# A change to a kernel

A Trainium2 kernel in raw Bass. Each change is traced through the code before it is run; then its result is given, and at the end why.

## The inputs

From the reference program:

~~~python
D_MODEL = 1024
BATCH = 1
SEQ = 512
DEPTH = 1
EPS = 1e-6
A_GROUPS = 8
A_GROUP_DIM = D_MODEL // A_GROUPS
A_WIDTH = A_GROUPS * A_GROUP_DIM
CHUNK = 128
B_HEADS = 8
B_HEAD_DIM = D_MODEL // 16
B_V_DIM = 2 * B_HEAD_DIM
QK_WIDTH = B_HEADS * 2 * B_HEAD_DIM
B_WIDTH = B_HEADS * B_V_DIM
Q_BLOCK = 128
IN_COLS = 2 * A_WIDTH + 2 * QK_WIDTH + B_WIDTH
N_GROUPS = 4
EXPERTS_PER_GROUP = 8
N_EXPERTS = N_GROUPS * EXPERTS_PER_GROUP
TOP_K = 2
D_EXPERT = D_MODEL // 4
MOE_BLOCK = 128
CHUNK_2 = 64
SB_BLOCK = 128
DN_HEADS = 4
DN_DK = 128
DN_DV = 128
DN_CONV = 4
SB_HEADS = 8
SB_DH = 64
DN_WIDTH = DN_HEADS * DN_DV
SB_WIDTH = SB_HEADS * SB_DH
N_BRANCH = 2
A_QKV1 = 2 * DN_HEADS * DN_DK + DN_WIDTH
A_Z1 = A_QKV1 + DN_WIDTH
A_B1 = A_Z1 + DN_HEADS
A_A1 = A_B1 + DN_HEADS
B_QKV1 = A_A1 + 3 * SB_WIDTH
B_Z1 = B_QKV1 + SB_WIDTH
G1 = B_Z1 + N_BRANCH * D_MODEL
PROJ_WIDTH = G1
_drawn_inputs = setup_inputs
def setup_inputs(seed=0):
    out = dict(first_inputs(seed))
    for name, value in second_inputs(seed + 1).items():
        if name != "x":
            out[name + "_2"] = value
    return out
def setup_inputs(seed=0):
    import zlib
    import numpy as np
    out = dict(_drawn_inputs(seed))
    spreads = {}
    factors = {'v_norm_g': 3.841,
     'b_s': 3.051,
     'q_norm_g': 4.395,
     'k_norm_g': 2.943,
     'lambda_k1': 5.281,
     'lambda_q2': 5.657,
     'sub_norm_g': 4.047,
     'b_gate': 3.865,
     'b_rg': 6.009,
     'b_re': 4.889,
     'norm_gain_2': 5.877,
     'b_gate_2': 8.0,
     'dn_out_gain_2': 8.0,
     'sb_q_gain_2': 8.0,
     'sb_k_gain_2': 8.0}
    for name, (base, spread) in spreads.items():
        noise = np.random.default_rng([zlib.crc32(name.encode()), seed]).standard_normal(out[name].shape)
        drawn = base * np.exp(spread * noise) if base else spread * noise
        out[name] = __import__('jax').numpy.asarray(drawn.astype(out[name].dtype))
    for name, factor in factors.items():
        out[name] = (out[name] * factor).astype(out[name].dtype)
    return out
~~~

## The kernel

This version passes the check below. Parts that the changes do not touch are left out, as marked.

~~~python
import collections
from contextlib import ExitStack
import concourse.bass as bass
import concourse.mybir as mybir
F32 = mybir.dt.float32
# ... lines 6 to 11 stand in the diff
MUL, ADD, SUB, MAX, MIN = ALU.mult, ALU.add, ALU.subtract, ALU.max, ALU.min
P = 128
BANKS = 8
BANK = 512
EPS = 1e-6
NEG = -1.0e30
class Signal:
    def __init__(self, sem, step=1):
        self.sem, self.step, self.count, self.at, self.counting = sem, step, 0, {}, True
    def mark(self, *event):
        self.count += self.step
        if event:
            assert self.counting or self.at[event] >= self.count, event
            if self.counting:
                self.at[event] = self.count
        return self.sem, self.step
    def also(self, *event):
        if self.counting:
            self.at[event] = self.count
    def now(self):
        return self.sem, self.count
    def __getitem__(self, event):
        event = event if isinstance(event, tuple) else (event,)
        return self.sem, self.at.get(event, 0) if self.counting else self.at[event]
# ... lines 36 to 38 left out
    def wait_ge(self, sem, value):
        if value > self.past.get(sem.name, 0):
            self.past[sem.name] = value
            self.e.wait_ge(sem, value)
class Counting:
    def matmul(self, *a, **k):
        return self
    transpose = activation = preload_act_table_set = matmul
    tensor_tensor = tensor_scalar = scalar_tensor_tensor = tensor_copy = tensor_reduce = reciprocal = matmul
    memset = affine_select = iota = dma_start = indirect_dma_start = wait_ge = then_inc = If = matmul
# ... lines 49 to 54 left out
class Banks:
    def __init__(self):
        self.of = {}
        self.begin()
    def begin(self):
        self.full, self.inside, self.before = collections.deque(range(BANKS)), [None] * BANKS, {}
    def take(self, key):
        b = self.full.popleft()
        self.before[key], self.inside[b], self.of[key] = self.inside[b], key, b
    def filled(self, key):
        self.full.append(self.of[key])
def build(nc, x, norm1_g, w_in, v_norm_g, w_s, b_s, q_norm_g, k_norm_g, lambda_q1, lambda_k1,
# ... lines 67 to 70 left out
    sem = lambda name: ctx.enter_context(nc.semaphore(name))
    sb = lambda name, shape, dt=F32: ctx.enter_context(nc.sbuf_tensor(name, shape, dt))
    SEQ, D = x.shape[1], x.shape[2]
    NT = SEQ // P
    KD = D // P
    HB = 4
    UNIT = 2048
# ... lines 78 to 81 left out
    NG, NE = w_rg.shape[2], w_re.shape[2]
# ... lines 83 to 85 left out
    CAP = 64
    EXTRA = (SEQ * TOPK) // (CAP + 1)
    PAIRS = NE // 2
# ... lines 89 to 91 left out
    SBH, SBD = 8, sb_q_gain_2.shape[1]
    TAPS = conv_w_2.shape[1]
    LEAD = TAPS - 1
    LEVELS = 6
    NB = 2 * DH
    N16 = NT * DH
    NH = DH * DK
    xn_dram = nc.dram_tensor("xn_scratch", [SEQ, D], F32, kind="Internal").ap()
    gate_dram = nc.dram_tensor("gate_scratch", [KD, P, SEQ], F32, kind="Internal").ap()
    x2_dram = nc.dram_tensor("x2_scratch", [SEQ, D], F32, kind="Internal").ap()
    NR, NS = 3, 2
    raw = sb("raw", [P, NR, UNIT])
    with nc.sbuf_tensor("w_plain", [P, 2 * NS, UNIT], F32) as w_plain:
        pass
    whi = sb("whi", [P, NS, UNIT], F32R)
    wlo = sb("wlo", [P, NS, UNIT], F32R)
    with nc.sbuf_tensor("h_plain", [P, 4, UNIT], F32) as h_plain:
        pass
    hthi = sb("hthi", [P, KD, SEQ], F32R)
    htlo = sb("htlo", [P, KD, SEQ], F32R)
    with nc.sbuf_tensor("y_plain", [P, 2, KD, SEQ], F32) as y_plain:
        pass
    yhi = sb("yhi", [P, KD, SEQ], F32R)
    ylo = sb("ylo", [P, KD, SEQ], F32R)
    m_all = sb("merged", [P, KD * SEQ])
    W = sb("work", [P, 4, UNIT])
    T = sb("scratch", [P, 5632])
    C = sb("consts", [P, 1536])
    SM = sb("smalls", [P, 2360])
    SI = sb("small_ints", [P, 192], I32)
# ... lines 122 to 127 stand in the diff
        return ap.unsqueeze(len(ap.shape)).broadcast_to(shape)
    def as_f32(ap):
        return ap.bitcast(F32)
    def tiles(ap):
        return ap.rearrange("p (i n) -> p i n", i=NT)
    def heads(ap):
# ... lines 134 to 140 left out
    def piece(whole, at, limit, shape):
# ... lines 142 to 144 left out
        a = whole[:, at[0]:at[0] + n]
        at[0] += n
        assert at[0] <= limit, at
# ... lines 148 to 152 left out
    ident, ones, upper, vcols = const(P), const(P), const(P), const(P)
    level = [const(P) for _ in range(LEVELS)]
# ... lines 155 to 157 left out
    def column(name, ap, n):
        at = v_at[0]
# ... lines 160 to 162 left out
    for name, ap, n in (
# ... lines 164 to 170 left out
        at = column(name, ap, n)
        column_loads.append((vrows[at:at + n, :], ap))
    for name, g in (("q1", q_norm_g), ("k1", k_norm_g), ("q2", sb_q_gain_2), ("k2", sb_k_gain_2)):
        at = column(name, g, 1)
# ... lines 175 to 177 left out
    g1, gv, bg, g2, g3, bg2 = (columns[n] for n in ("g1", "gv", "bg", "g2", "g3", "bg2"))
# ... lines 179 to 314 left out
    pe, ve, ac, po = (Signal(sem(f"{n}_done")) for n in ("tensor", "vector", "scalar", "pool"))
# ... lines 316 to 329 left out
    bank = Banks()
    def inside(*key):
        return PS[:, bank.of[key] if not pe.counting else 0, :]
    def emptied(key):
        done = ("out", *(key or ()))
        return ve[done] if done in ve.at else ac[done] if done in ac.at else (pe.sem, 0)
# ... lines 336 to 380 left out
    NAT = tiles(W[:, 0:3, :].rearrange("p a n -> p (a n)"))
    UB = T[:, 1024:1024 + 2 * (SEQ + 4)].rearrange("p (u n) -> p u n", u=2)
    SGB = T[:, 2560:2560 + 2 * SEQ].rearrange("p (u n) -> p u n", u=2)
    CV = W[:, 3, :].rearrange("p (c n) -> p c n", c=HB)
    bat = T[0:NB, 3584:3584 + SEQ]
    ZA = m_all[:, 0:UNIT].rearrange("p (c n) -> p c n", c=HB)
    ZB = m_all[:, UNIT:2 * UNIT].rearrange("p (c n) -> p c n", c=HB)
    places = [T[:, n * BANK:(n + 1) * BANK] for n in range(11)]
# ... lines 389 to 396 left out
    beside_nat = {"qb": raw[:, 1, :], "kb": raw[:, 2, :]}
    PAUSE = 5
    spread = lambda a, i: bc(by_tile(a, i), [P, DH, DK])
    each = lambda a: a.unsqueeze(1).broadcast_to([P, DH, P])
    O = NAT[:, :, 2 * NH:3 * NH]
    sq_out = T[:, 0:UNIT]
    tmp2 = T[:, UNIT:UNIT + 2 * BANK].rearrange("p (u n) -> p u n", u=2)
    SQ2 = T[:, 0:UNIT]
# ... lines 405 to 419 stand in the diff
        def fresh(*key):
            bank.take(key)
            on.wait_ge(*emptied(bank.before[key]))
            return PS[:, bank.of[key], :]
        def turn(o, i):
            n = i.shape[0]
            return e.transpose(o, i, ident[0:n, 0:n])
# ... lines 427 to 430 left out
        def normalise_by_tile(tag):
            on.wait_ge(*po["ident"])
            for k in range(KD):
                bank.take((tag, k))
            for i in range(NT):
                on.wait_ge(*(ve[tag, "xs", i] if i < NT - 1 else ac[tag, "xs", i]))
                for k in range(KD):
                    if i == 0:
                        on.wait_ge(*emptied(bank.before[tag, k]))
                    m = turn(PS[:, bank.of[tag, k], i * P:i * P + P], xs[:, i, k * P:k * P + P])
# ... lines 441 to 451 left out
        def router(i):
            of = slice(i * (NG + NE), (i + 1) * (NG + NE))
# ... lines 454 to 463 left out
        def part(name, b, kh, turned, hi, lo, ready=None, by_k=None):
# ... lines 465 to 467 left out
            for c in range(HB):
# ... lines 469 to 472 left out
                for k in range(HB):
# ... lines 474 to 477 left out
                    if kh == 0 and k == 0:
                        on.wait_ge(*emptied(bank.before[key]))
# ... lines 480 to 495 left out
        def product(name, b, turned, hi, lo, ready=None, by_k=None, first=0):
# ... lines 497 to 499 left out
        def natural_in_steps(name, b, ready):
# ... lines 501 to 503 left out
            for c0 in range(0, HB, 2):
                for c in (c0, c0 + 1):
                    bank.take((name, b, c))
                for kh in range(n):
                    for c in (c0, c0 + 1):
                        cols, key = slice(c * P, c * P + P), (name, b, c)
                        wh, wl = parts[kh]
                        for k in range(HB):
# ... lines 512 to 514 left out
                            if kk == 0:
                                on.wait_ge(*emptied(bank.before[key]))
# ... lines 517 to 526 left out
        on.wait_ge(*po["ident"])
        ps = fresh("vectors")
        e.transpose(ps[:, 0:P], vrows[:, :], ident).then_inc(*pe.mark("vectors"))
# ... lines 530 to 532 left out
        for b in range(2):
            product("va", b, False, hthi, htlo, by_k=lambda k: ve["out", "n1", k])
            if b == 0:
                on.wait_ge(*po["spatial"])
# ... lines 537 to 653 left out
        ps = fresh("biases")
# ... lines 655 to 658 left out
        for _ in part("wo", 1, 0, False, hthi, htlo, by_k=merged):
# ... lines 660 to 673 left out
        ps = fresh("rank")
# ... lines 675 to 677 left out
        e.matmul(rp, upper, both5, start=True, stop=False, skip_group_check=True)
# ... lines 679 to 683 left out
        ps = fresh("info")
# ... lines 685 to 689 left out
        ps = fresh("info weights")
# ... lines 691 to 703 left out
        def up(m, a):
# ... lines 705 to 711 left out
            for k in range(KD):
                for x in range(2):
                    rows_ = slice(x * CAP, x * CAP + CAP)
# ... lines 715 to 726 left out
        def down(m):
            u, j = m % 2, unit["down", m][0]
            w = [raw_place(j + x).rearrange("p (k n) -> p k n", k=2) for x in range(2)]
            for half in range(2):
# ... lines 731 to 735 left out
                for k in range(2):
                    for x in range(2):
                        rows_ = slice(x * CAP, x * CAP + CAP)
# ... lines 739 to 802 left out
        ps = fresh("ba")
# ... lines 804 to 808 left out
        ps = fresh("dta")
# ... lines 810 to 812 left out
        for _ in part("za", 0, 0, True, hthi, htlo, h_ready):
            pass
        ps = fresh("bat")
# ... lines 816 to 821 left out
        for _ in part("za", 0, 1, True, hthi, htlo, h_ready):
            pass
        ps = fresh("sums")
# ... lines 825 to 836 left out
        for _ in part("zb", 0, 0, True, hthi, htlo, h_ready):
# ... lines 838 to 863 left out
        def delta_tile(i):
            kT_, kbT, _, qdT, _, dec, MT, TI, TT, qkT, nwT, GR = sets[i % 2]
# ... lines 866 to 896 left out
            for c in range(2):
                R = slice(64 * c, 64 * c + 64)
# ... lines 899 to 917 left out
                m.then_inc(*pe.mark(("qS", c), i))
# ... lines 919 to 939 left out
        for n, _ in enumerate(part("zb", 0, 1, True, hthi, htlo, h_ready)):
# ... lines 941 to 949 left out
        for _ in beside:
# ... lines 951 to 959 left out
        def product_around(name, b, hi, lo, ready, early):
            j0, n = unit[name, b]
            for c in range(HB):
                bank.take((name, b, c))
            for kh in range(2):
                j = j0 + kh
                wh, wl = halves(j)
                for c in range(HB):
# ... lines 968 to 970 left out
                    if kh == 0:
                        on.wait_ge(*emptied(bank.before[key]))
                    for k in range(HB):
                        kk, cols = kh * HB + k, slice(c * P, c * P + P)
                        m = passes(PS[:, bank.of[key], :], hi[:, kk, cols], lo[:, kk, cols], wh[:, k, :],
                                   wl[:, k, :], kk == 0, kk == KD - 1)
                    if kh:
                        m.then_inc(*pe.mark(*key))
                        bank.filled(key)
                    elif c == HB - 1:
                        m.then_inc(*pe.mark("unit", j))
                if kh == 0:
                    early()
            pe.also("unit", j)
# ... lines 985 to 1042 stand in the diff
            product("u2a", b, True, yhi[:, 0:4, :], ylo[:, 0:4, :], by_k=lambda k: ve["ya2", k])
        for b in range(2):
            product("g2b", b, True, hthi, htlo, h_ready)
        for b in range(2):
            product("u2b", b, True, yhi[:, 4:8, :], ylo[:, 4:8, :], by_k=lambda k: ve["yb2", k])
        for b in range(2):
            product("out", b, False, hthi, htlo, by_k=lambda k: ve["merged2", k])
    def vector(e):
        on = Waits(e)
        tt, ts, stt = e.tensor_tensor, e.tensor_scalar, e.scalar_tensor_tensor
        t_at[0] = TEMPORARIES
        next_unit = [0]
        def settle():
            on.wait_ge(*ve.now())
        def red(o, a, op, neg=False):
            return e.tensor_reduce(o, a, AX_X, op, negate=neg)
        def split():
            j = next_unit[0]
            next_unit[0] += 1
            hi, lo = split_place(j)
            on.wait_ge(*ac["hi", j])
            tt(lo, raw_place(j), as_f32(hi), SUB).then_inc(*ve.mark("lo", j))
        def mean_square(tag, n, count):
            ts(rms_tmp[:, 0:n], stat[tag][0], 1.0 / count, EPS, MUL, ADD).then_inc(*ve.mark("mean", tag))
# ... lines 1067 to 1069 left out
        def inverse_root(tag, n):
            v, _, y, h = (rms_tmp[:, i * 32:i * 32 + n] for i in range(4))
            r = stat[tag][1]
            on.wait_ge(*ac["root", tag])
            stt(h, y, -0.5, y, MUL, MUL).then_inc(*ve.mark())
# ... lines 1075 to 1077 left out
            stt(r, h, 1.5, y, ADD, MUL).then_inc(*ve.mark())
            return r
        def normalise(tag, gains, before=()):
# ... lines 1081 to 1085 left out
            for i in range(NT - 1):
                ts(xs[:, i, :], s[:, i, :], r[:, i:i + 1], None, MUL).then_inc(*ve.mark(tag, "xs", i))
# ... lines 1088 to 1090 left out
            for k in range(KD):
                on.wait_ge(*ac["hi", tag, k])
# ... lines 1093 to 1110 left out
        on.wait_ge(*ac["ba hi"])
        tt(wbal, wba, as_f32(wbah), SUB).then_inc(*ve.mark("ba split"))
        for b in range(2):
# ... lines 1114 to 1126 left out
            for g in range(4):
# ... lines 1128 to 1133 left out
                stt(tiles(tmp), tiles(inside("z", gg)), gv[:, gg:gg + 1],
                    bsb[:, gg * P:gg * P + P].unsqueeze(1).broadcast_to([P, NT, P]), MUL, ADD).then_inc(
# ... lines 1136 to 1139 left out
                on.wait_ge(*ac["ya hi", gg])
                tt(ylo[:, gg, :], tmp, as_f32(yhi[:, gg, :]), SUB).then_inc(*ve.mark("ya", gg))
# ... lines 1142 to 1151 left out
        ts(lam3[0:1, :], lam3[0:1, :], -LAM_INIT, None, ADD).then_inc(*ve.mark("lam"))
        def gains_and_distances():
            on.wait_ge(*pe["nlam"])
            e.tensor_copy(nlam, inside("nlam")[:, 0:1]).then_inc(*ve.mark("out", "nlam"))
            ts(sg8, sg, 1.0 - LAM_INIT, None, MUL).then_inc(*ve.mark())
            for n, a in (("q1", gq8["q1"]), ("q2", gq8["q2"])):
                ts(a, columns[n], HD ** -0.5, None, MUL).then_inc(*ve.mark("gains"))
            on.wait_ge(*po["iota"])
# ... lines 1160 to 1434 left out
        for n in range(2):
            of = slice(n * NT, (n + 1) * NT)
# ... lines 1437 to 1575 left out
        for n in range(2):
            part, tag = NAT[:, :, n * NH:(n + 1) * NH], f"len{n}"
# ... lines 1578 to 1616 left out
        def delta_tile(i):
            kT_, kbT, _, qdT, _, dec, MT, TI, TT, qkT, nwT, GR = sets[i % 2]
# ... lines 1619 to 1635 left out
            for l in range(1, LEVELS):
                if l < LEVELS - 1:
                    on.wait_ge(*pe[("Q", l), i])
                    tt(BT, MT, each(level[l + 1]), MUL).then_inc(*ve.mark("BT", i, l + 1))
# ... lines 1640 to 1657 left out
            for c in range(2):
                R = slice(64 * c, 64 * c + 64)
                on.wait_ge(*pe[("wS", c), i])
                if c:
                    on.wait_ge(*pe[("qS", 0), i])
                elif i:
                    on.wait_ge(*pe[("qS", 1), i - 1])
                settle()
                tt(vn[R], u_[R], heads(inside(("wS", c), i))[R], ADD).then_inc(*ve.mark("out", ("wS", c), i))
# ... lines 1667 to 1669 left out
                on.wait_ge(*pe[("qS", c), i])
# ... lines 1671 to 1688 left out
        def beside_steps():
            for name in ("qb", "kb"):
# ... lines 1691 to 1706 left out
                tt(d, d, bc(r, [P, 32, SBD]), MUL).then_inc(*ve.mark(name, 0, "normed"))
# ... lines 1708 to 1727 left out
        for _ in beside:
# ... lines 1729 to 1739 left out
        for h in range(DH):
# ... lines 1741 to 1743 left out
            stt(tmp2[:, h % 2, :], inside("ya2", h), dng, ZA[:, h, :], MUL, MUL).then_inc(*ve.mark("out", "ya2", h))
            on.wait_ge(*ac["ya2 hi", h])
            tt(ylo[:, h, :], tmp2[:, h % 2, :], as_f32(yhi[:, h, :]), SUB).then_inc(*ve.mark("ya2", h))
        ve.also("delta out")
        split()
        on.wait_ge(*pe["turned", "kb", 0, HB - 1])
# ... lines 1750 to 1781 stand in the diff
            split()
        for b in range(2):
            split()
            for c in range(HB):
                k = b * HB + c
                on.wait_ge(*pe["u2a", b, c])
                on.wait_ge(*ac["out", "g2a", 1, HB - 1])
# ... lines 1789 to 1794 left out
        for b in range(2):
            for _ in range(2):
                if next_unit[0] < UNITS:
                    split()
            for c in range(HB):
                cols = slice(b * BANK, b * BANK + BANK)
# ... lines 1801 to 1804 left out
    def scalar(e):
        on = Waits(e)
        next_unit, table = [0], [None]
        def settle():
            on.wait_ge(*ac.now())
# ... lines 1810 to 1814 left out
        def act(o, i, f, bias=0.0, scale=1.0, accum_out=None):
            need = {ACT.Exp: LOGS, ACT.Ln: LOGS, ACT.Sigmoid: "sigmoid_and_others"}.get(f)
            if need:
                use(need)
            if accum_out is None:
                return e.activation(o, i, f, bias=bias, scale=scale)
            return e.activation(o, i, f, bias=bias, scale=scale, accum_out=accum_out)
        def split():
            j = next_unit[0]
            next_unit[0] += 1
            hi, _ = split_place(j)
            on.wait_ge(*raw_got[raw_slot[j]][j])
            if split_prior[j] is not None:
                on.wait_ge(*pe["unit", split_prior[j]])
            act(hi, raw_place(j), ACT.Copy).then_inc(*ac.mark("hi", j))
        def root(tag, n):
            v, l, y, _ = (rms_tmp[:, i * 32:i * 32 + n] for i in range(4))
            on.wait_ge(*ve["mean", tag])
            act(l, v, ACT.Ln).then_inc(*ac.mark())
            settle()
            act(y, l, ACT.Exp, scale=-0.5).then_inc(*ac.mark("root", tag))
        def normalise(tag, gains, ready, before=()):
# ... lines 1837 to 1846 left out
            act(xs[:, NT - 1, :], s[:, NT - 1, :], ACT.Copy, scale=stat[tag][1][:, NT - 1:NT]).then_inc(
                *ac.mark(tag, "xs", NT - 1))
            on.wait_ge(*ve["out", "vectors"])
            for k in range(KD):
                on.wait_ge(*pe[tag, k])
                act(hthi[:, k, :], inside(tag, k), ACT.Copy, scale=gains[:, k:k + 1]).then_inc(*ac.mark("hi", tag, k))
        def natural_block(name, b, dst, squares, free=()):
            for c in range(HB):
# ... lines 1855 to 1858 left out
                act(o, inside(name, b, c), ACT.Copy).then_inc(*ac.mark("out", name, b, c))
                if squares is not None:
                    settle()
                    act(tiles(squares)[:, c, :], o, ACT.Square).then_inc(*ac.mark())
# ... lines 1863 to 1870 left out
        act(wbah, wba, ACT.Copy).then_inc(*ac.mark("ba hi"))
        for b in range(2):
# ... lines 1873 to 1879 left out
            for c in range(HB):
# ... lines 1881 to 1883 left out
                act(ut[:, c, :], inside("u", b, c), ACT.Copy).then_inc(*ac.mark("out", "u", b, c))
            for g in range(4):
                gg = b * 4 + g
                on.wait_ge(*ve["gated", gg])
                act(yhi[:, gg, :], spat_tmp[:, g % 2, :], ACT.Copy).then_inc(*ac.mark("ya hi", gg))
        on.wait_ge(*ve["lam sums"])
        act(lam2[0:1, :], lam1[0:1, :], ACT.Exp).then_inc(*ac.mark("lam"))
        def gates(name, bias, c0, ready):
            for b in range(2):
                split()
                split()
                for c in range(HB):
                    k = b * HB + c
                    on.wait_ge(*pe[name, b, c])
                    for r in ready:
                        on.wait_ge(*r)
                    act(gate[:, k, :], inside(name, b, c), ACT.Sigmoid, bias=bias[:, c0 + k:c0 + k + 1]).then_inc(
                        *ac.mark("out", name, b, c))
# ... lines 1902 to 1954 left out
        def beside_attention(half):
            for step in range(GATED + KD * 2):
                if step in SPLITS:
                    split()
                at = step % (KD * HB) - HB * HB
# ... lines 1960 to 2139 left out
        def silu_gate(name, free, blocks=range(HB)):
# ... lines 2141 to 2150 left out
        act(ab, ab, ACT.Exp, scale=-1.0).then_inc(*ac.mark())
        settle()
        act(ab, ab, ACT.Ln, bias=1.0).then_inc(*ac.mark())
        act(ea, dta[:, DH:], ACT.Exp).then_inc(*ac.mark("softplus"))
        for n in range(2):
# ... lines 2156 to 2159 left out
            act(tiles(W[:, 3, :]), NAT[:, :, n * NH:(n + 1) * NH], ACT.Square).then_inc(
# ... lines 2161 to 2163 left out
        act(edl, edl, ACT.Exp).then_inc(*ac.mark())
        act(gend, sums[:, 2 * N16:], ACT.Exp).then_inc(*ac.mark())
        act(egc, gc, ACT.Exp).then_inc(*ac.mark("decays"))
        silu_gate("za", lambda c: ve["silu", 10 + c])
        split()
        def turn4(i, name, dst):
            on.wait_ge(*pe[name, i])
            act(dst, heads(inside(name, i)), ACT.Copy).then_inc(*ac.mark("out", name, i))
# ... lines 2172 to 2178 left out
        def weighted(i):
            dec = sets[i % 2][5]
            on.wait_ge(*ve["dec", i])
            act(dec, dec, ACT.Exp).then_inc(*ac.mark("decay", i))
# ... lines 2183 to 2186 left out
        def delta_tile(i):
            kT_, kbT, _, qdT, _, dec, MT, TI, TT, qkT, nwT, GR = sets[i % 2]
            Q = kbT
            Vn = heads(NAT[:, i, 2 * NH:3 * NH])
            on.wait_ge(*(ve["tiles clear"] if i < 2 else ve["finished", i - 2]))
# ... lines 2192 to 2195 left out
            for l in range(1, LEVELS):
# ... lines 2197 to 2199 left out
                act(Q, heads(inside(("Q", l), i)), ACT.Copy).then_inc(*ac.mark("out", ("Q", l), i))
# ... lines 2201 to 2203 left out
            act(nwT, heads(inside("nw", i)), ACT.Copy, scale=-1.0).then_inc(*ac.mark("out", "nw", i))
            yield "state"
            for c in range(2):
                R = slice(64 * c, 64 * c + 64)
# ... lines 2208 to 2213 left out
                on.wait_ge(*pe[("qS", c), i])
                act(Vn[R], heads(inside(("qS", c), i))[R], ACT.Copy).then_inc(*ac.mark("out", ("qS", c), i))
# ... lines 2216 to 2224 left out
        def beside_steps():
            before = None
            for name in ("qb", "kb"):
                dst = tiles(beside_nat[name])
                for c in range(HB):
# ... lines 2230 to 2234 left out
                    if before:
                        on.wait_ge(*ve[before])
                    else:
                        on.wait_ge(*ve["lo", LATE - 2])
                        on.wait_ge(*ve["tiles clear"])
                    before = "sums", name, c
                    act(beside_sq, inside(name, 0, c), ACT.Square).then_inc(*ac.mark("squares", name, c))
                    act(dst[:, c, :], inside(name, 0, c), ACT.Copy).then_inc(*ac.mark("out", name, 0, c))
# ... lines 2243 to 2261 left out
        while chains:
            for c in list(chains):
# ... lines 2264 to 2266 left out
        for _ in beside:
# ... lines 2268 to 2270 left out
        act(tiles(sq_out), O, ACT.Square).then_inc(*ac.mark("o squares"))
        root("dout", N16)
        for h in range(DH):
            on.wait_ge(*ve["out", "ya2", h])
            act(yhi[:, h, :], tmp2[:, h % 2, :], ACT.Copy).then_inc(*ac.mark("ya2 hi", h))
        natural_block("vb", 0, W[:, 0, :], None, [pe["ya2", DH - 1]])
# ... lines 2277 to 2319 stand in the diff
        for k in range(KD):
            ac.also("merged2", "gate", k)
        merge_second(1, "merged2", pe["g2b", 1, HB - 1])
        split()
        split()
    def gpsimd(e):
        on = Waits(e)
        def settle():
            on.wait_ge(*po.now())
        e.memset(ident, 0.0).then_inc(*po.mark())
        settle()
        e.affine_select(out=ident, in_=ident, compare_op=ALU.not_equal, fill=1.0, base=0, pattern=[[-1, P]],
                        channel_multiplier=1).then_inc(*po.mark("ident"))
        settle()
        e.memset(ones, 1.0).then_inc(*po.mark("ones"))
        settle()
        e.affine_select(out=upper, in_=ones, compare_op=ALU.is_gt, fill=0.0, base=0, pattern=[[1, P]],
                        channel_multiplier=-1).then_inc(*po.mark("upper"))
        on.wait_ge(*ws_got["all"])
        e.affine_select(out=wsn, in_=wsn, compare_op=ALU.is_ge, fill=0.0, base=0, pattern=[[0, G_A], [-1, P]],
                        channel_multiplier=1).then_inc(*po.mark("spatial"))
# ... lines 2341 to 2343 left out
        e.iota(dist_i, pattern=[[1, BANK]], base=-(SEQ - P), channel_multiplier=-1).then_inc(*po.mark("iota"))
        on.wait_ge(*ve["dist"])
        e.affine_select(out=dist, in_=dist, compare_op=ALU.is_ge, fill=NEG, base=SEQ - P, pattern=[[-1, BANK]],
                        channel_multiplier=1).then_inc(*po.mark("dist"))
        e.iota(iot_i, pattern=[[1, P]], base=0, channel_multiplier=0).then_inc(*po.mark("count"))
        e.iota(toki, pattern=[[P, NT]], base=1, channel_multiplier=1).then_inc(*po.mark("tokens"))
# ... lines 2350 to 2356 left out
        def gather(m):
# ... lines 2358 to 2361 left out
            e.indirect_dma_start(out=XG[:, m % 2, :], out_offset=None, in_=xn_dram,
                                 in_offset=bass.IndirectOffsetOnAxis(ap=idx[:, m:m + 1], axis=0),
                                 bounds_check=SEQ - 1, oob_is_err=False).then_inc(*xg_got[m % 2].mark(m))
# ... lines 2365 to 2380 left out
        with e.If(v):
# ... lines 2382 to 2385 left out
            for j in range(EXTRA):
                if j:
                    more.wait_ge(*ov_y[j - 1])
                of = idx[:, PAIRS + j:PAIRS + j + 1]
                e.indirect_dma_start(out=oxg, out_offset=None, in_=xn_dram,
                                     in_offset=bass.IndirectOffsetOnAxis(ap=of, axis=0), bounds_check=SEQ - 1,
                                     oob_is_err=False).then_inc(*ov_xg.mark(j))
                more.wait_ge(*ov_ve["down", j, 1])
                e.indirect_dma_start(out=x2_dram, out_offset=bass.IndirectOffsetOnAxis(ap=of, axis=0), in_=oxg,
                                     in_offset=None, bounds_check=SEQ - 1, oob_is_err=False,
                                     compute_op=ADD).then_inc(*ov_y.mark(j))
            more.wait_ge(*ov_y[EXTRA - 1])
        on.wait_ge(*ve["out", "n3", KD - 1])
        ii, jj = T[:, 0:P].bitcast(I32), T[:, P:2 * P].bitcast(I32)
        e.iota(ii, pattern=[[1, P]], base=0, channel_multiplier=0).then_inc(*po.mark())
        e.iota(jj, pattern=[[0, P]], base=0, channel_multiplier=1).then_inc(*po.mark("distance"))
    def sync(e):
        on = Waits(e)
        def load(j):
            s, prior = raw_slot[j], raw_prior[j]
            if prior is None:
                if Y_SLOT <= s < M_SLOT:
                    on.wait_ge(*pe["ub", 1, HB - 1])
                    if s == Y_SLOT + 3:
                        on.wait_ge(*ve["gain", NT - 1])
                elif W_SLOT <= s < Y_SLOT:
                    on.wait_ge(*pe["wo", 1, HB - 1])
                elif M_SLOT <= s < T_SLOT:
                    on.wait_ge(*x1_put["all"])
                    on.wait_ge(*ve["gain", NT - 1])
                elif s >= T_SLOT:
                    on.wait_ge(*ve["overflow"])
                    on.wait_ge(*pe["info weights"])
            elif MOE <= prior < TWO:
                on.wait_ge(*pe["unit", prior])
            elif prior < LATE <= j and s:
                on.wait_ge(*pe["turned", "kb" if s == 2 else "qb", 0, HB - 1])
# ... lines 2423 to 2426 left out
        for i in range(NT):
            e.dma_start(m_all[:, i * D:(i + 1) * D], xv[:, i, :]).then_inc(*x_got[i].mark(i))
# ... lines 2429 to 2457 left out
        on.wait_ge(*ve["merged", "sum", KD - 1])
        e.dma_start(xw, xv).then_inc(*xw_got.mark("all"))
        e.dma_start(g2_rows, norm2_g[0:1, :].broadcast_to([P, D])).then_inc(*g2_got.mark("all"))
# ... lines 2461 to 2476 left out
                        *ov_w.mark(j))
            more.wait_ge(*ov_y[EXTRA - 1])
        on.wait_ge(*yo_put[PAIRS - 1])
        on.wait_ge(*x1_put["all"])
        for i in range(NT):
            e.dma_start(x1[:, i, :], x2_dram[i * P:i * P + P, :]).then_inc(*x2_tile[i].mark(i))
# ... lines 2483 to 2490 stand in the diff
                cols = slice(b * BANK, b * BANK + BANK)
                on.wait_ge(*ve["result", b, c])
                e.dma_start(out[0, c * P:c * P + P, cols], xw[:, c, cols]).then_inc(*out_put.mark())
        on.wait_ge(*out_put.now())
    programs = tensor, vector, scalar, gpsimd, sync
    for program in programs:
# ... lines 2497 to 2500 left out
    with nc.Block() as block:
        @block.sync
        def _(e):
            sync(e)
        @block.tensor
        def _(e):
            tensor(e)
        @block.vector
        def _(e):
            vector(e)
        @block.scalar
        def _(e):
            scalar(e)
        @block.gpsimd
        def _(e):
# ... lines 2516 to 2522 left out
def kernel(**inputs):
# ... lines 2524 to 2528 left out
    for name in INPUTS:
        a = np.ascontiguousarray(inputs[name])
        arrays[f"in_{name}"] = a
        args.append(nc.dram_tensor(f"in_{name}", a.shape, mybir.dt.from_np(a.dtype),
                                   kind="ExternalInput").ap())
    shape = inputs["x"].shape
    args.append(nc.dram_tensor("result", shape, F32, kind="ExternalOutput").ap())
# ... lines 2536 to 2538 left out
~~~

## The check

Each version is built for the chip and then run in the instruction-level simulator with its race detector on. The run must end, and the outputs must be finite and agree with the reference within bounds. A version can fail by a data race, a semaphore race, a deadlock, NaN or inf, wrong values, a read of memory that it has not written, or a refusal by the build. The simulator fills memory that was never written with NaN and refuses most reads of bytes that still belong to an earlier tile.

## Change 1, to the kernel above

~~~diff
--- before.py
+++ after.py
@@ -6,6 +6,7 @@
 F32R = mybir.dt.float32r
 I32 = mybir.dt.int32
 U32 = mybir.dt.uint32
+BF16 = mybir.dt.bfloat16
 ALU = mybir.AluOpType
 ACT = mybir.ActivationFunctionType
 AX_X = mybir.AxisListType.X
@@ -122,6 +123,7 @@
     SX = sb("extra_tiles", [P, NE], I32)
     wba_r = sb("wba_r", [P, 2, KD * 2 * DH], F32R)
     vrows = sb("vector_rows", [P, P])
+    mask = sb("mask", [P, 2, P], BF16)
     idx = sb("slot_tokens", [P, COLS], U32)
     PS = ctx.enter_context(nc.psum_tensor("PS", [P, BANKS, BANK], F32))
     def bc(ap, shape):
@@ -405,15 +407,20 @@
     qS = W[:, 1, :].rearrange("p (c n) -> p c n", c=HB)
     kS = W[:, 2, :].rearrange("p (c n) -> p c n", c=HB)
     vS = tiles(W[:, 0, :])
-    tri, nones, negm = level[0], level[1], level[2]
+    tri, nones = level[0], level[1]
     widths = [SEQ - P * j for j in range(NT)]
-    offs = [sum(widths[:j]) for j in range(NT)]
-    SPW = sum(widths)
-    SP_ = T[:, 0:2 * SPW].rearrange("p (u n) -> p u n", u=2)
-    A_ = T[:, 2 * SPW:4 * SPW].rearrange("p (u n) -> p u n", u=2)
-    L_ = W[:, 3, :].rearrange("p (u n) -> p u n", u=4)
-    OUT_ = T[:, 4 * SPW:4 * SPW + BANK]
-    backward = list(reversed(range(NT)))
+    offs = {3: 0, 2: P, 1: 3 * P, 0: 6 * P}
+    rounds = [((3, 2), 0, 3 * P), ((1,), 3 * P, 3 * P), ((0,), 6 * P, 4 * P)]
+    sticks = [(pair, *r) for pair in range(SBH // 2) for r in rounds]
+    STICKS, RING, STEEP = len(sticks), 3, 17.0
+    SP_ = T[:, 0:4 * 10 * P].rearrange("p (b u n) -> p b u n", b=2, u=2)
+    shares = [W[:, 3, 8 * P:14 * P], m_all[:, 0:6 * P], m_all[:, 6 * P:12 * P], W[:, 3, 0:8 * P]]
+    shares = [a.rearrange("p (u n) -> p u n", u=2) for a in shares]
+    shares_of = lambda s: shares[s // 3 % 2 if s % 3 == 0 else 1 + s % 3]
+    OUT_ = T[:, 40 * P:40 * P + BANK]
+    stick_banks = lambda s: PS[:, 2 * (s % RING):2 * (s % RING) + 2, :]
+    out_bank = lambda pair: 2 * RING + pair % 2
+    before = dict.fromkeys(range(BANKS))
     TEMPORARIES = t_at[0]
     def tensor(e):
         on = Waits(e)
@@ -985,58 +992,76 @@
         product_around("vb", 0, hthi, htlo, h_ready, delta_output)
         for name in ("qb", "kb"):
             turn_block(name, 0, beside_nat[name], ve[name, 0, "normed"])
-        def stick_scores(h, j):
-            R = slice(64 * (h % 2), 64 * (h % 2) + 64)
-            ps = fresh("stick", h, j)
+        for n in range(BANKS):
+            bank.take(("claimed", n))
+            before[bank.of["claimed", n]] = bank.before["claimed", n]
+        def stick_scores(s):
+            pair, blocks, at, w = sticks[s]
+            z = stick_banks(s)
+            if len(blocks) > 1:
+                on.wait_ge(*ve["cleared", pair])
+            elif s < RING:
+                for u in range(2):
+                    on.wait_ge(*emptied(before[2 * s + u]))
+            else:
+                on.wait_ge(*ac["out", "stick", s - RING])
             on.wait_ge(*ac["out", "turned", "qb", 0, HB - 1])
             on.wait_ge(*ac["out", "turned", "kb", 0, HB - 1])
-            e.matmul(ps[:, 0:widths[j]], kS[R, h // 2, j * P:j * P + P], qS[R, h // 2, j * P:SEQ], start=True, stop=True,
-                     skip_group_check=True).then_inc(*pe.mark("stick", h, j))
-        def stick_weights(h, j):
-            u, ps = h % 2, PS[:, bank.of["stick", h, j], :]
-            on.wait_ge(*ve["keep", h, j])
+            for j in blocks:
+                o = offs[j] - at
+                for u in range(2):
+                    R = slice(64 * u, 64 * u + 64)
+                    m = e.matmul(z[:, u, o:o + widths[j]], kS[R, pair, j * P:j * P + P], qS[R, pair, j * P:SEQ],
+                                 start=len(blocks) == 1, stop=False, skip_group_check=True)
             on.wait_ge(*ve["tri"])
-            e.matmul(ps[:, 0:P], ident, negm, start=False, stop=False, skip_group_check=True)
-            for j2 in range(j, NT):
-                m = e.matmul(ps[:, (j2 - j) * P:widths[j]], tri if j2 == j else nones,
-                             SP_[:, u, offs[j2]:offs[j2] + widths[j2]], start=False, stop=j2 == NT - 1,
-                             skip_group_check=True)
-            m.then_inc(*pe.mark("rest", h, j))
-            bank.filled(("stick", h, j))
-        def stick_values(h):
-            u, pair = h % 2, h // 2
-            if u == 0:
-                fresh("stick out", pair)
-            o3 = tiles(PS[:, bank.of["stick out", pair], :])
-            on.wait_ge(*ac["out", "stick", h, 0])
+            for j in blocks:
+                o = offs[j] - at
+                for u in range(2):
+                    m = e.matmul(z[:, u, o:o + P], mask[:, 0, :], mask[:, 1, :], start=False, stop=True, skip_group_check=True)
+            m.then_inc(*pe.mark("stick", s))
+        def stick_rest(s):
+            pair, blocks, at, w = sticks[s]
+            z = stick_banks(s)
+            on.wait_ge(*ve["keep", s])
+            for j in blocks:
+                o = offs[j] - at
+                for j2 in range(j, NT):
+                    for u in range(2):
+                        m = e.matmul(z[:, u, o + (j2 - j) * P:o + widths[j]], tri if j2 == j else nones,
+                                     SP_[:, pair % 2, u, offs[j2]:offs[j2] + widths[j2]], start=False, stop=j2 == NT - 1,
+                                     skip_group_check=True)
+            m.then_inc(*pe.mark("rest", s))
+        def stick_values(pair):
+            b = out_bank(pair)
+            on.wait_ge(*(emptied(before[b]) if pair < 2 else ve["out", "stick out", pair - 2]))
             on.wait_ge(*ac["out", "vb", 0, HB - 1])
-            for i in range(NT):
-                for j in range(i + 1):
-                    lo_ = offs[j] + (i - j) * P
-                    m = e.matmul(o3[:, i, 64 * u:64 * u + 64], A_[:, u, lo_:lo_ + P], vS[:, j, h * SBD:(h + 1) * SBD],
-                                 start=j == 0, stop=j == i)
-            m.then_inc(*pe.mark("stick values", h))
-            if u:
-                bank.filled(("stick out", pair))
-        def stick_out(pair):
-            ps = fresh("yb2", pair)
-            on.wait_ge(*ac["out", "stick out", pair])
-            for i in range(NT):
-                m = turn(ps[:, i * P:i * P + P], OUT_[:, i * P:i * P + P])
-            m.then_inc(*pe.mark("yb2", pair))
-            bank.filled(("yb2", pair))
-        for j in backward:
-            stick_scores(0, j)
-        for h in range(SBH + 1):
-            for j in backward:
-                if h < SBH:
-                    stick_weights(h, j)
-                if h + 1 < SBH:
-                    stick_scores(h + 1, j)
-                if j == NT - 2 and h:
-                    stick_values(h - 1)
-                if j == 0 and h and h % 2 == 0:
-                    stick_out((h - 1) // 2)
+            for s in (3 * pair + 2, 3 * pair + 1, 3 * pair):
+                _, blocks, at, w = sticks[s]
+                on.wait_ge(*ac["out", "stick", s])
+                for j in reversed(blocks):
+                    o = offs[j] - at
+                    for u in range(2):
+                        h, rows_ = 2 * pair + u, slice(SBD * u, SBD * u + SBD)
+                        m = e.matmul(PS[rows_, b, j * P:SEQ], vS[:, j, h * SBD:(h + 1) * SBD],
+                                     shares_of(s)[:, u, o:o + widths[j]], start=j == 0, stop=j == NT - 1,
+                                     skip_group_check=True)
+            m.then_inc(*pe.mark("stick values", pair))
+        stick_scores(0)
+        stick_scores(1)
+        for s in range(STICKS):
+            stick_rest(s)
+            if s + 2 < STICKS:
+                stick_scores(s + 2)
+            if s and s % 3 == 0:
+                stick_values(s // 3 - 1)
+        stick_values(SBH // 2 - 1)
+        for s in range(STICKS - RING, STICKS):
+            for u in range(2):
+                bank.inside[2 * (s % RING) + u] = "stick", s
+                bank.full.append(2 * (s % RING) + u)
+        for pair in (SBH // 2 - 2, SBH // 2 - 1):
+            bank.inside[out_bank(pair)] = "stick out", pair
+            bank.full.append(out_bank(pair))
         for b in range(2):
             product("g2a", b, True, hthi, htlo, h_ready)
         for b in range(2):
@@ -1750,32 +1775,54 @@
         settle()
         tt(tri, upper, ones, SUB).then_inc(*ve.mark())
         settle()
-        ts(negm, tri, -NEG, None, MUL).then_inc(*ve.mark())
+        ts(mask[:, 1, :], tri, -NEG, None, MUL).then_inc(*ve.mark())
+        e.tensor_copy(mask[:, 0, :], ident).then_inc(*ve.mark())
         ts(nones, ones, -1.0, None, MUL).then_inc(*ve.mark("tri"))
-        split()
-        def stick_softplus(h, j):
-            u, w = h % 2, widths[j]
-            li = h * NT + NT - 1 - j
-            s_ = SP_[:, u, offs[j]:offs[j] + w]
-            on.wait_ge(*ac["softplus", h, j])
-            if h > 1:
-                on.wait_ge(*pe["rest", h - 2, 0])
-            stt(s_, inside("stick", h, j)[:, 0:w], 0.0, L_[:, li % 4, 0:w], MAX, ADD).then_inc(*ve.mark("l", li))
-            settle()
-            tt(s_[:, 0:P], s_[:, 0:P], upper, MUL).then_inc(*ve.mark("keep", h, j))
+        def stick_held(s):
+            pair, blocks, at, w = sticks[s]
+            on.wait_ge(*pe["stick", s])
+            if pair > 1:
+                on.wait_ge(*pe["rest", 3 * pair - 4])
+            ts(SP_[:, pair % 2, :, at:at + w], stick_banks(s)[:, :, 0:w], STEEP, None, MIN).then_inc(
+                *ve.mark("held", s))
+        def stick_softplus(s):
+            pair, blocks, at, w = sticks[s]
+            sp = SP_[:, pair % 2, :, at:at + w]
+            on.wait_ge(*ac["log part", s])
+            tt(sp, stick_banks(s)[:, :, 0:w], sp, MAX).then_inc(*ve.mark("keep", s))
         def stick_out(pair):
-            on.wait_ge(*pe["yb2", pair])
-            tt(OUT_, inside("yb2", pair), ZB[:, pair, :], MUL).then_inc(*ve.mark("out", "yb2", pair))
+            on.wait_ge(*pe["stick values", pair])
+            if pair:
+                on.wait_ge(*ac["yb2 hi", pair - 1])
+                settle()
+            tt(OUT_, PS[:, out_bank(pair), :], ZB[:, pair, :], MUL).then_inc(*ve.mark("out", "stick out", pair))
+        def stick_low(pair):
             on.wait_ge(*ac["yb2 hi", pair])
             tt(ylo[:, 4 + pair, :], OUT_, as_f32(yhi[:, 4 + pair, :]), SUB).then_inc(*ve.mark("yb2", pair))
-        for j in backward:
-            stick_softplus(0, j)
-        for h in range(SBH + 1):
-            for j in backward:
-                if h + 1 < SBH:
-                    stick_softplus(h + 1, j)
-                if j == 0 and h and h % 2 == 0:
-                    stick_out((h - 1) // 2)
+        def stick_clear(pair):
+            if pair:
+                on.wait_ge(*ac["out", "stick", 3 * pair - 3])
+            else:
+                for u in range(2):
+                    on.wait_ge(*emptied(before[u]))
+            e.memset(stick_banks(0)[:, :, 0:3 * P], 0.0).then_inc(*ve.mark("cleared", pair))
+        stick_clear(0)
+        stick_held(0)
+        stick_held(1)
+        for s in range(STICKS):
+            stick_softplus(s)
+            if s > 4 and s % 3 == 2:
+                stick_low(s // 3 - 1)
+            if 0 < s < STICKS - 1:
+                stick_held(s + 1)
+            if s == 1:
+                split()
+            if s % 3 == 1 and s // 3 + 1 < SBH // 2:
+                stick_clear(s // 3 + 1)
+            if s > 3 and s % 3 == 1:
+                stick_out(s // 3 - 1)
+        stick_out(SBH // 2 - 1)
+        stick_low(SBH // 2 - 1)
         ve.also("stick end")
         for b in range(2):
             split()
@@ -2277,43 +2324,34 @@
         turn_block("qb", 0, W[:, 1, :], gq8["q2"], [pe["ya2", DH - 1]])
         split()
         turn_block("kb", 0, W[:, 2, :], columns["k2"], [pe["ya2", DH - 1]])
-        split()
-        def stick_softplus(h, j):
-            w, li = widths[j], h * NT + NT - 1 - j
-            l = L_[:, li % 4, 0:w]
-            on.wait_ge(*pe["stick", h, j])
-            on.wait_ge(*(ve["l", li - 4] if li > 3 else pe["turned", "kb", 0, HB - 1]))
-            act(l, inside("stick", h, j)[:, 0:w], ACT.Abs).then_inc(*ac.mark())
-            settle()
-            act(l, l, ACT.Exp, scale=-1.0).then_inc(*ac.mark())
-            settle()
-            act(l, l, ACT.Ln, bias=1.0).then_inc(*ac.mark("softplus", h, j))
-        def stick_weights(h, j):
-            u, w = h % 2, widths[j]
-            on.wait_ge(*pe["rest", h, j])
-            if h > 1:
-                on.wait_ge(*pe["stick values", h - 2])
-            act(A_[:, u, offs[j]:offs[j] + w], inside("stick", h, j)[:, 0:w], ACT.Exp).then_inc(
-                *ac.mark("out", "stick", h, j))
-        for j in backward:
-            stick_softplus(0, j)
-        for h in range(SBH + 1):
-            for j in backward:
-                if h < SBH:
-                    stick_weights(h, j)
-                if h + 1 < SBH:
-                    stick_softplus(h + 1, j)
-                if j == NT - 2 and h and (h - 1) % 2:
-                    pair = (h - 1) // 2
-                    on.wait_ge(*pe["stick values", h - 1])
-                    if pair:
-                        on.wait_ge(*ve["yb2", pair - 1])
-                    act(OUT_, inside("stick out", pair), ACT.Copy).then_inc(*ac.mark("out", "stick out", pair))
-                if j == 0 and h and h % 2 == 0:
-                    pair = (h - 1) // 2
-                    on.wait_ge(*ve["out", "yb2", pair])
-                    act(yhi[:, 4 + pair, :], OUT_, ACT.Copy).then_inc(*ac.mark("yb2 hi", pair))
-        gates("g2a", bg2, 0, [pe["stick values", SBH - 1], pe["yb2", 3]])
+        def stick_log(s):
+            pair, blocks, at, w = sticks[s]
+            sp = SP_[:, pair % 2, :, at:at + w]
+            on.wait_ge(*ve["held", s])
+            act(sp, sp, ACT.Exp).then_inc(*ac.mark())
+            settle()
+            act(sp, sp, ACT.Ln, bias=1.0).then_inc(*ac.mark("log part", s))
+        def stick_shares(s):
+            pair, blocks, at, w = sticks[s]
+            on.wait_ge(*pe["rest", s])
+            if s // 3 >= (2 if s % 3 == 0 else 1):
+                on.wait_ge(*pe["stick values", s // 3 - (2 if s % 3 == 0 else 1)])
+            act(shares_of(s)[:, :, 0:w], stick_banks(s)[:, :, 0:w], ACT.Exp).then_inc(*ac.mark("out", "stick", s))
+        def stick_high(pair):
+            on.wait_ge(*ve["out", "stick out", pair])
+            act(yhi[:, 4 + pair, :], OUT_, ACT.Copy).then_inc(*ac.mark("yb2 hi", pair))
+        stick_log(0)
+        stick_log(1)
+        for s in range(STICKS):
+            stick_shares(s)
+            if s > 3 and s % 3 == 1:
+                stick_high(s // 3 - 1)
+            if s + 2 < STICKS:
+                stick_log(s + 2)
+            if s == 0:
+                split()
+        stick_high(SBH // 2 - 1)
+        gates("g2a", bg2, 0, [pe["stick values", SBH // 2 - 1]])
         for b in range(2):
             split()
         gates("g2b", bg2, KD, [ve["first merged"]])
@@ -2483,8 +2521,7 @@
         on.wait_ge(*x2_tile[NT - 1][NT - 1])
         for j in range(TWO + NR, UNITS):
             load(j)
-        on.wait_ge(*pe["yb2", 3])
-        on.wait_ge(*pe["stick values", SBH - 1])
+        on.wait_ge(*pe["stick values", SBH // 2 - 1])
         e.dma_start(xw, x2_dram.rearrange("(i p) d -> p i d", p=P)).then_inc(*x2_got.mark("all"))
         for b in range(2):
             for c in range(HB):
~~~

### Trace

1. Hunks in order.
 - `BF16` is added, and `mask` `[P, 2, P]` bf16 (512 bytes per partition) is allocated.
 - Layout: `offs` becomes {3:0, 2:128, 1:384, 0:768}. There are 12 `sticks`, `SP_` is `T[:, 0:5120]` and `OUT_` is `T[:, 5120:5632]`. The `shares` lie in `W[:, 3]` and `m_all[:, 0:1536]`. Sticks use banks 0-5, outputs use 6 and 7, and `before` is new.
 - PE: all eight banks are claimed, scores and mask come before softplus, values are written transposed, and `yb2` turns are gone.
 - VectorE: `held`, `keep`, `cleared`, `stick out`, `yb2` marks; one `split()` moves into the loop.
 - ScalarE: `stick_log`, `stick_shares`, `stick_high`; one `split()` moves.
 - SyncE and `gates`: the waits become `pe["stick values", 3]`.

2. Space. The printed tensors in bytes per partition are raw 24576, whi and wlo 32768, hthi and htlo 32768, yhi and ylo 32768, merged 16384, work 32768, scratch 22528, consts 6144, smalls 9440, small_ints 768, extra_tiles 128, wba_r 512 and vector_rows 512. They sum to 212064. With COLS = 16 + 15 = 31, `idx` adds 124, giving 212188, and `mask` makes it 212700. The Trainium skill's SBUF page gives 224 - 16, about 208 KiB, or about 212,800. That leaves about 100 bytes. The definition of `COLS` and any extra allocation are left out, so this is tight but shows no overflow.

3. Ranges. `SP_` is 4*10*128 = 5120, and `OUT_` ends at 5632, the width of `T`. The widths are 512, 384, 256 and 128. Round 0 holds block 3 at 0:128 and block 2 at 128:384. Rounds 1 and 2 start at o = 0 with 384 and 512 columns. `shares` sizes are 768, 768, 768 and 1024, matching `2*w`. `W[:, 3, 0:1024]` and `W[:, 3, 1024:1792]` are disjoint. `m_all` is used only to 1536, while `ZB` begins at 2048.

4. Does the mask give the same numbers? `upper` is 1 where column > partition, so `tri` is -1 where the query index is at or below the key. `mask[:, 1, :]` is -1e30 there and zero elsewhere, which bf16 can hold. The identity product adds it after the score. On masked elements, min gives about -1e30, Exp gives 0, Ln(1+0) gives 0, and `tt(..., MAX)` gives 0, as the removed product with `upper` did. For z above 17 the log part is about 17 and MAX returns z. Below it, log(1+e^z) exceeds z. Exp(17) is about 2.4e7, so nothing overflows even with gains of 8. The mathematics holds.

5. Are partial sums lost in the two-block round? If both blocks used `start=True`, block 2 would clear block 3's bits. The code has `start=len(blocks) == 1`, so round 0 never starts a group. Instead `e.memset(stick_banks(0)[:, :, 0:3 * P], 0.0)` precedes it. The Trainium skill's PSUM page accepts zero seeding without `first_mm` on this chip: a set bit adds to zero, a clear one overwrites. After the scores the bits are set, so mask and rest add. Rounds 1 and 2 have one score matmul per bank, with `start=True` over the full width.

6. Rest sums. For j = 0, j2 = 0..3 writes from column j2*128 to 512, which has `widths[j2]` columns. It reads `SP_` at offsets 768, 384, 128 and 0. Rounds run (3,2), then 1, then 0, so earlier `keep` counts already cover those bytes. `tri` as stationary subtracts keys at or after the output key, and `nones` subtracts later blocks whole. This agrees with the old formula.

7. Transposed values. Stationary `vS[:, j, h*64:...]` is 128 x 64 and moving `shares` is 128 x w, giving 64 x w at partitions 0 or 64, columns j*128:512. The product is therefore features by queries, the form the old transpose made. The order is j = 0, 1, 2, 3, and j = 0 starts the full 512 columns. Head u = 1 starts after head u = 0 in the same bank: does it clear u = 0's bits? The zero region is bank times written quadrants. Partitions 0-63 and 64-127 share none, so both groups survive.

8. Bank ownership. The claims record each bank's last tenant. Round 0, pair 0: VectorE waits `emptied(before[0])` and `emptied(before[1])` before the memset, and PE waits `cleared`. Sticks 1 and 2 wait on tenants of banks 2-5. Stick 4 waits `ac["out", "stick", 1]`. Stick 3 waits `ve["cleared", 1]`, itself behind `ac["out", "stick", 0]`. Outputs 2 and 3 wait for the VectorE reads of outputs 0 and 1. At the end banks 0-7 return once each, under keys whose `out` marks exist on ScalarE or VectorE. Whether all eight were in `full` at the claim depends partly on omitted lines; every printed take has its fill.

9. SBUF reuse. `held` for pair 2 waits `pe["rest", 2]`, the last reader of buffer 0 (3*2-4 = 2), and pair 3 waits rest 5. `shares(6)` waits values 0, and `shares(4)` waits values 0 for its single buffer. The removed guard on `W[:, 3]` was `pe["turned", "kb", ...]`; `pe["rest", 0]` is later in PE order. The first share in `m_all` waits `pe["rest", 3]`, behind `keep` 3 and so behind VectorE's `ZA` reads. The first `SP_` write waits `pe["stick", 0]`, which follows the turned `kb` output and hence the ScalarE reads of `tmp2`.

10. Cycle check, first trips. VectorE runs clear 0, held 0, held 1, softplus 0, softplus 1, held 2, split. ScalarE runs log 0, log 1, shares 0, log 2, split. PE runs score 0, score 1, rest 0, score 2. Log 2 needs held 2, which needs score 2 and log 1, both earlier. VectorE's split waits `ac["hi", j]`, and that ScalarE split needs only held 2 from this loop. Both engines keep their split counts.

11. Middle trips, s = 3..5. PE issues rest 3, score 5, values 0, rest 4, score 6. VectorE trip 4 does softplus 4, held 5, clear 2 (needs shares 3), out 0 (needs values 0). ScalarE trip 4 does shares 4 (needs values 0), high 0, log 6. Log 6 needs held 6 in VectorE trip 5, which comes after low 0; low 0 needs high 0, already before log 6. Score 6 needs clear 2. No cycle. Last: out 2 at s = 10, low 2 at s = 11, then out 3 and low 3 after PE's values 3; `high` 3 follows ScalarE's loop.

12. `OUT_` reuse. Out 1 waits `ac["yb2 hi", 0]` and settles over low 0, issued two trips earlier. `ylo` waits `yb2 hi`. `stick_log` in place settles between Exp and Ln; `keep` waits for `log part`.

13. Removed `pe["yb2", 3]` waits. The old wait covered PE reads of `OUT_`, and PE no longer reads it. `pe["stick values", 3]` lies behind rest 11 and all share reads. `gates` also follows `stick_high(3)`, so behind the last `ZB` read. The exact places of `gate` and `xw` are left out.

14. Operands. bf16 with bf16 into fp32 PSUM is legal. VectorE takes one PSUM tensor per instruction, and its memset is fp32. `tensor_copy(mask[:, 0, :], ident)` completes before `tri`, which PE waits for. Score row tiles u = 0 and u = 1 write different banks, so they cannot collide.

15. Weighing. No fault is found. The riskiest access is the unstarted round-0 accumulation over recycled banks, closed by `ve["cleared", pair]` behind `ac["out", "stick", 3 * pair - 3]`. Residual doubt lies in the roughly 100 spare bytes and the unseen buffer placements. The forecast is a pass.

Verdict before the run: it passes the check (chance of passing: 79 in 100).

### Result

The version passed the check. It also gave the right result on a Trainium2 chip.

## Why change 1 passed

A near version produced NaN or inf:

~~~text
NonfiniteError: dt.float32@PS_set:[[4096, 128], [512, 2], [1, 384]]_acted has 2781 nonfinite elements, 2.8289794921875%
~~~

From that version to this one (the hunks that bear on the fault; 6 others are left out):

~~~diff
--- before.py
+++ after.py
@@ -1011,5 +1013,10 @@
                     R = slice(64 * u, 64 * u + 64)
                     m = e.matmul(z[:, u, o:o + widths[j]], kS[R, pair, j * P:j * P + P], qS[R, pair, j * P:SEQ],
-                                 start=len(blocks) == 1, stop=True, skip_group_check=True)
+                                 start=len(blocks) == 1, stop=False, skip_group_check=True)
+            on.wait_ge(*ve["tri"])
+            for j in blocks:
+                o = offs[j] - at
+                for u in range(2):
+                    m = e.matmul(z[:, u, o:o + P], mask[:, 0, :], mask[:, 1, :], start=False, stop=True, skip_group_check=True)
             m.then_inc(*pe.mark("stick", s))
         def stick_rest(s):
@@ -1770,4 +1776,6 @@
         tt(tri, upper, ones, SUB).then_inc(*ve.mark())
         settle()
+        ts(mask[:, 1, :], tri, -NEG, None, MUL).then_inc(*ve.mark())
+        e.tensor_copy(mask[:, 0, :], ident).then_inc(*ve.mark())
         ts(nones, ones, -1.0, None, MUL).then_inc(*ve.mark("tri"))
         def stick_held(s):
@@ -1782,9 +1790,5 @@
             sp = SP_[:, pair % 2, :, at:at + w]
             on.wait_ge(*ac["log part", s])
-            tt(sp, stick_banks(s)[:, :, 0:w], sp, MAX).then_inc(*ve.mark())
-            settle()
-            d = SP_[:, pair % 2, :, at:at + len(blocks) * P].rearrange("p u (b n) -> p u b n", b=len(blocks))
-            tt(d, d, upper.unsqueeze(1).unsqueeze(1).broadcast_to([P, 2, len(blocks), P]), MUL).then_inc(
-                *ve.mark("keep", s))
+            tt(sp, stick_banks(s)[:, :, 0:w], sp, MAX).then_inc(*ve.mark("keep", s))
         def stick_out(pair):
             on.wait_ge(*pe["stick values", pair])
@@ -2434,10 +2438,4 @@
         e.iota(ii, pattern=[[1, P]], base=0, channel_multiplier=0).then_inc(*po.mark())
         e.iota(jj, pattern=[[0, P]], base=0, channel_multiplier=1).then_inc(*po.mark("distance"))
-        for s in range(STICKS):
-            on.wait_ge(*ac["out", "stick", s])
-            for b, _ in enumerate(sticks[s][1]):
-                d = shares_of(s)[:, :, b * P:b * P + P]
-                e.affine_select(out=d, in_=d, compare_op=ALU.is_gt, fill=0.0, base=0, pattern=[[0, 2], [1, P]],
-                                channel_multiplier=-1).then_inc(*po.mark("shares", s))
     def sync(e):
         on = Waits(e)
~~~

The weakest place is the second Exp, in `stick_shares`. It runs on whole PSUM blocks, including keys at or after the query.

There `keep` contributes zero for the element itself. Without a mask, Exp could therefore see a raw score z. In fp32 that overflows near 88.7.

The line that prevents it is `z[:, u, o:o + P], mask[:, 0, :], mask[:, 1, :], start=False`. It adds -1e30 before `held`, so the first Exp, the log part, the MAX and the final Exp all give 0 there. An allowed element subtracts its own softplus, which is at least z, so its exponent stays near or below 0.

The near version multiplied the softplus by `upper` and zeroed the shares with `affine_select` only after Exp. Its message names a PSUM operand of 2 by 384 columns, marked acted: 2781 of 98304 elements, 2.829%. That fits `stick_shares` in round 0 or 1; the stick is likely, not named. `STEEP` is not the cause: it bounds the Exp that runs on `SP_` in SBUF, while the message names a PSUM operand.

The rule, masking before Exp, comes from the code and the message. The removed kernel was protected by its `ident, negm` product, issued before the weights' Exp.

The trace in hindsight. The forecast was right. Step 4 came nearest: it places the mask after the score and follows it to zero. Its "nothing overflows" tests only Exp(17); the Exp of the shares, where the near version broke, is never worked through.

Step 8 is false in "every printed take has its fill": the fill for `fresh("vectors")`, for one, is not printed.

Step 9 is false in "The first share in `m_all` waits `pe["rest", 3]`". Stick 1 uses `shares[2]`, which is `m_all[:, 6 * P:12 * P]`, and waits rest 1. That lies behind `keep` 1, after the `ZA` reads, so the place still closes.

Steps 2, 8 and 13 lean on left-out lines. The pass settles that the build found space, and the sound chip result supports the values.

To carry over. When a causal mask moves relative to an Exp, work out the largest exponent at the masked elements as well as the kept ones; zeroing after the Exp does not stop an overflow that the checker reports.
